# A change to a kernel

A Trainium2 kernel in Tile. Each change is traced through the code before it is run; then its result is given, and at the end why.

## The inputs

From the reference program:

~~~python
D_MODEL = 1024
BATCH = 1
SEQ = 256
DEPTH = 1
CONV_WIDTH = 512
CONV_KERNEL = 31
N_HEADS = 8
QK_NOPE_DIM = 64
QK_ROPE_DIM = 32
V_HEAD_DIM = 64
Q_LORA_RANK = 384
KV_LORA_RANK = 256
ROPE_THETA = 10000.0
Q_BLOCK = 128
QK_HEAD_DIM = QK_NOPE_DIM + QK_ROPE_DIM
MLA_WIDTH = N_HEADS * V_HEAD_DIM
D_FF = 2816
FFN_KERNEL = 3
N_BRANCHES = 2
NORM_EPS = 1e-6
IN_SPLITS = (2 * CONV_WIDTH, Q_LORA_RANK, KV_LORA_RANK, QK_ROPE_DIM, N_BRANCHES * D_MODEL)
D_IN = 2 * CONV_WIDTH + Q_LORA_RANK + KV_LORA_RANK + QK_ROPE_DIM + N_BRANCHES * D_MODEL
DEPTH_2 = 2
N_META = 16
N_MIXERS = 2
SB_HEADS = 16
SB_HEAD_DIM = D_MODEL // SB_HEADS
LRU_WIDTH = D_MODEL
LRU_BLOCKS = 8
LRU_BLOCK_DIM = LRU_WIDTH // LRU_BLOCKS
CONV_WIDTH_2 = 4
LRU_C = 8.0
D_FF_2 = 4 * D_MODEL
EPS = 1e-6
N_SB_LAYERS = (DEPTH_2 + 1) // 2
N_LRU_LAYERS = DEPTH_2 // 2
_drawn_inputs = setup_inputs
def setup_inputs(seed=0):
    out = dict(first_inputs(seed))
    for name, value in second_inputs(seed + 1).items():
        if name != "x":
            out[name + "_2"] = value
    return out
def setup_inputs(seed=0):
    import zlib
    import numpy as np
    out = dict(_drawn_inputs(seed))
    spreads = {}
    factors = {'norm1_g': 5.263,
     'conv_dw_b': 2.981,
     'conv_ln_g': 4.969,
     'conv_ln_b': 5.7,
     'b_conv_out': 3.214,
     'q_norm_g': 8.0,
     'kv_norm_g': 8.0,
     'norm2_g': 3.275,
     'ffn_dw_b': 3.198,
     'norm_mix_2': 3.075,
     'lru_conv_b_2': 24.9,
     'lru_b_rg_2': 124.831,
     'lru_b_ig_2': 29.64,
     'norm_final_2': 23.736,
     'norm_mlp_2': 4.487}
    for name, (base, spread) in spreads.items():
        noise = np.random.default_rng([zlib.crc32(name.encode()), seed]).standard_normal(out[name].shape)
        drawn = base * np.exp(spread * noise) if base else spread * noise
        out[name] = __import__('jax').numpy.asarray(drawn.astype(out[name].dtype))
    for name, factor in factors.items():
        out[name] = (out[name] * factor).astype(out[name].dtype)
    return out
~~~

## The kernel

This version passes the check below.

~~~python
from collections import deque
from contextlib import ExitStack
import numpy as np
import concourse.bass as bass
import concourse.tile as tile
from concourse import mybir
F32 = mybir.dt.float32
F32R = mybir.dt.float32r
I32 = mybir.dt.int32
AF = mybir.ActivationFunctionType
ALU = mybir.AluOpType
AX = mybir.AxisListType
EVERYWHERE = {AF.Identity, AF.Copy, AF.Square, AF.Abs, AF.Relu}
PSUM = bass.MemoryType.PSUM
P = 128
D = 1024
S = 256
NM = 16
T = S + NM
KD = D // P
EPS = 1e-6
UB = 16
HB = 8
N_RAW = 3
N_SPLIT = 6
LOOK = 4
GELU_AT = 4
Y_AT = {4: (0,), 5: (1, 2), 6: (3, 4, 5), 7: (6, 7)}
REC_GATES = {3: (0,), 4: (1,), 5: (2, 3), 6: (4,), 7: (5, 6)}
NATIVE = {"w_uq", "w_ukv", "w_g"}
NAT_GATES = (1, 5, 9, 13)
NB = (3, 3, 2, 1, 5, 14)
WARM = 5
HEADS = 8
FF = 2816
NFF = FF // P
SB_HEADS = 16
NH2 = 4096 // P
MLA_SCALE = 96.0 ** -0.5
NEG = -1e30
VEC = {}
_off = 0
for _n, _c in (("norm1_g", 8), ("conv_dw_w", 4 * 31), ("conv_dw_b", 4), ("conv_ln_g", 4),
               ("conv_ln_b", 4), ("b_conv_out", 8), ("q_norm_g", 3), ("kv_norm_g", 2),
               ("norm2_g", 8), ("ffn_dw_w", 3 * 44), ("ffn_dw_b", 44), ("norm_f_g", 8),
               ("mix0", 8), ("mix1", 8), ("mlp0", 8), ("mlp1", 8), ("lru_conv_w", 32),
               ("lru_conv_b", 8), ("lru_b_rg", 8), ("lru_b_ig", 8), ("lru_lambda", 8),
               ("norm_final", 8)):
    VEC[_n] = (_off, _c)
    _off += _c
NVEC = _off
CST = {}
_off = 0
for _n, _c in (("ident", 128), ("negtri", 128), ("comb", 128), ("mask", 432),
               ("freq", 1), ("phase", 1)):
    CST[_n] = (_off, _c)
    _off += _c
NCST = _off
def constants():
    c = np.zeros((P, NCST), np.float32)
    def put(name, a):
        o, n = CST[name]
        c[:, o:o + n] = a
    i = np.arange(P)
    put("ident", np.eye(P))
    put("negtri", -(i[:, None] >= i[None, :]).astype(np.float32))
    comb = np.zeros((P, P), np.float32)
    for r in range(64, 128):
        comb[r, 64 + (r % 32)] = 1.0
        comb[r, 96 + (r % 32)] = 1.0
    put("comb", comb)
    tri = np.where(i[:, None] >= i[None, :], NEG, 0.0)
    mask = np.zeros((P, 432))
    mask[:, 0:128] = tri
    mask[:, 272:400] = tri
    mask[:, 416:432] = tri[:, :16]
    put("mask", mask)
    inv = (1.0 / (np.float32(10000.0) ** (np.arange(0, 32, 2, dtype=np.float32) / np.float32(32)))).astype(np.float32)
    f = np.zeros(P, np.float32)
    ph = np.full(P, np.pi / 2, np.float32)
    for r in range(64, 128):
        f[r] = inv[r % 16]
    ph[96:112] = np.pi
    ph[112:128] = 0.0
    put("freq", f[:, None])
    put("phase", ph[:, None])
    return c
def cut(*sizes):
    edges = np.cumsum((0,) + sizes)
    assert edges[-1] == 8
    return [list(range(a, b)) for a, b in zip(edges, edges[1:])]
GROUPS = {
    "w_mla": cut(4, 1, 1, 1, 1), "w_co": cut(4, 1, 1, 1, 1), "w_out": cut(4, 1, 1, 1, 1),
    "w_down": cut(2, 1, 1, 1, 1, 1, 1), "sb_o": cut(5, 1, 1, 1), "down0": cut(2, 1, 1, 1, 1, 1, 1),
    "lru_out": cut(6, 1, 1), "down1": cut(2, 1, 1, 1, 1, 1, 1),
}
def weight_plan():
    plan = []
    def cols(name, c0, nk):
        for k in range(nk):
            plan.append((name, k, c0))
    def groups(name, nk):
        for ms in GROUPS[name]:
            for k in range(nk):
                for m in ms:
                    plan.append((name, k, m * P))
    for c in range(4):
        cols("w_a", (6 + 4 + c) * P, 8)
        cols("w_a", (6 + c) * P, 8)
    for m in range(6):
        cols("w_a", m * P, 8)
    for m in range(8):
        cols("w_uq", m * P, 3)
    for m in range(4):
        cols("w_ukv", m * P, 2)
    for k in range(2):
        for m in range(4):
            plan.append(("w_ukv", k, 512 + m * P))
    for m in range(16):
        cols("w_g" if m in NAT_GATES else "w_a", (14 + m) * P, 8)
    groups("w_mla", 4)
    groups("w_co", 4)
    groups("w_out", 8)
    for j in range(NFF):
        cols("w_up", j * P, 8)
        cols("w_up", FF + j * P, 8)
    groups("w_down", NFF)
    for p in range(8):
        for s in range(3):
            cols("sb_qkv", s * D + p * P, 8)
    groups("sb_o", 8)
    for m in range(NH2):
        cols("up0", m * P, 8)
    groups("down0", NH2)
    for m in range(8):
        cols("lru_in", D + m * P, 8)
    for m in range(8):
        cols("lru_in", m * P, 8)
    groups("lru_out", 8)
    for m in range(NH2):
        cols("up1", m * P, 8)
    groups("down1", NH2)
    return plan
PLAN = weight_plan()
NBLK = len(PLAN)
NU = (NBLK + UB - 1) // UB
class Stream:
    def __init__(self, nc, w_ap, raw_pool, split_pool):
        self.nc, self.w = nc, w_ap
        self.raw_pool, self.split_pool = raw_pool, split_pool
        self.raw, self.half, self.done = {}, {}, {}
        self.n_dma = self.n_half = self.pos = 0
        self.nhalf = (NBLK + HB - 1) // HB
    def dma(self):
        u = self.n_dma
        if u >= NU:
            return
        t = self.raw_pool.tile([P, UB * P], F32, tag="raw", name=f"raw{u}")
        n = min(UB, NBLK - u * UB) * P
        self.nc.sync.dma_start(out=t[:, :n], in_=self.w[u][:, :n])
        self.raw[u] = t
        self.done[u] = 0
        self.n_dma += 1
    def dma_first(self):
        t = self.raw[0] = self.raw_pool.tile([P, UB * P], F32, tag="raw", name="raw0")
        self.done[0] = 0
        self.n_dma = 1
        for o in range(0, UB * P, 512):
            self.nc.sync.dma_start(out=t[:, o:o + 512], in_=self.w[0][:, o:o + 512])
            yield
    def parts(self, h, src, n, step, what):
        hi, lo = self.half[h]
        for q in range(0, n, step):
            r = slice(q, q + step)
            if what & 1:
                self.nc.scalar.copy(out=hi[:, r], in_=src[:, r])
            if what & 2:
                self.nc.vector.tensor_tensor(out=lo[:, r], in0=src[:, r], in1=hi[:, r].bitcast(F32),
                                             op=ALU.subtract)
    def native(self, h):
        return PLAN[h * HB][0] in NATIVE
    def split(self):
        h = self.n_half
        if h >= self.nhalf or h - N_SPLIT >= self.pos // HB:
            return False
        per = UB // HB
        u = h // per
        while self.n_dma <= u:
            self.dma()
        n = min(HB, NBLK - h * HB) * P
        o = (h % per) * HB * P
        src = self.raw[u][:, o:o + n]
        if self.native(h):
            self.half[h] = (src, None)
        else:
            hi = self.split_pool.tile([P, HB * P], F32R, tag="wh", name=f"wh{h}")
            lo = self.split_pool.tile([P, HB * P], F32R, tag="wl", name=f"wl{h}")
            self.half[h] = (hi, lo)
            if h == 0:
                self.first = (src, n)
            else:
                self.parts(h, src, n, 512 if h < 2 else n, 3)
            self.done[u] += 1
        self.n_half += 1
        self.refill()
        return True
    def refill(self):
        per = UB // HB
        while self.raw:
            u = min(self.raw)
            if self.done[u] < min(per, self.nhalf - u * per):
                break
            del self.raw[u]
            self.dma()
    def ahead(self, look=LOOK):
        self.refill()
        while self.n_half < self.pos // HB + look:
            if not self.split():
                break
    def take(self, key, n=1):
        b = self.pos
        for i in range(n):
            assert PLAN[b + i] == key if n == 1 else PLAN[b + i][0] == key, (PLAN[b + i], key)
        h, o = divmod(b, HB)
        assert o + n <= HB
        while self.n_half <= h:
            assert self.split()
        hi, lo = self.half[h]
        self.pos += n
        if self.pos % HB == 0:
            del self.half[h]
            if lo is None:
                self.done[h // (UB // HB)] += 1
        r = slice(o * P, (o + n) * P)
        return hi[:, r], None if lo is None else lo[:, r]
def build(tc, wall, x_t, meta_t, pos, vec, cst, gw, out):
    nc = tc.nc
    ctx = ExitStack()
    with ctx:
        ctx.enter_context(tc.manual_schedule(engines={mybir.EngineType.PE, mybir.EngineType.SP}))
        enter = ctx.enter_context
        raw_pool = enter(tc.tile_pool(name="raw", bufs=N_RAW))
        split_pool = enter(tc.tile_pool(name="split", bufs=N_SPLIT))
        one = enter(tc.tile_pool(name="one", bufs=1))
        row = enter(tc.tile_pool(name="row", bufs=1))
        tmp = enter(tc.tile_pool(name="tmp", bufs=2))
        ps = enter(tc.tile_pool(name="ps", bufs=1, space=PSUM))
        bg = deque()
        def psum(tag, bufs):
            return ps.tile([P, 512], F32, tag="ps", bufs=8, name="ps_" + tag)
        def mm_tile():
            return psum("mm", 3)
        def t272(tag, bufs=2, dt=F32):
            return tmp.tile([P, T], dt, tag=tag, bufs=bufs, name=tag)
        vec_t = one.tile([P, NVEC], F32, name="vec_t")
        cst_t = one.tile([P, NCST], F32, name="cst_t")
        xres = one.tile([P, KD, T], F32, name="xres")
        w = Stream(nc, wall, raw_pool, split_pool)
        def v(name, i=0, n=1):
            o, _ = VEC[name]
            return vec_t[:, o + i:o + i + n]
        def c(name):
            o, n = CST[name]
            return cst_t[:, o:o + n]
        ident = c("ident")
        ones = one.tile([P, P], F32, name="ones")
        ident_r = one.tile([P, P], F32R, name="ident_r")
        nones_r = one.tile([P, P], F32R, name="nones_r")
        ntri_r = one.tile([P, P], F32R, name="ntri_r")
        mask_r = one.tile([P, 432], F32R, name="mask_r")
        def tables(name):
            i = nc.scalar.preload_act_table_set(name)
            tc.stamp_issue_order_token(i.ins, "tables")
        def act(out, in_, func, **kw):
            i = nc.scalar.activation(out=out, in_=in_, func=func, **kw)
            if func not in EVERYWHERE:
                tc.stamp_issue_order_token(i.ins, "tables")
            return i
        def operand(tag, n=KD):
            h = one.tile([P, n, T], F32R, tag=tag + "h", name=tag + "h")
            l = one.tile([P, n, T], F32R, tag=tag + "l", name=tag + "l")
            return h, l
        def split(src, hi, lo):
            nc.scalar.copy(out=hi, in_=src)
            nc.vector.tensor_tensor(out=lo, in0=src, in1=hi.bitcast(F32), op=ALU.subtract)
        def split_v(src, hi, lo):
            nc.vector.tensor_copy(hi, src)
            nc.vector.tensor_tensor(out=lo, in0=src, in1=hi.bitcast(F32), op=ALU.subtract)
        def split_g(src, g, hi, lo):
            act(out=hi, in_=src, func=AF.Identity, scale=g)
            nc.vector.scalar_tensor_tensor(out=lo, in0=src, scalar=g, in1=hi.bitcast(F32),
                                           op0=ALU.mult, op1=ALU.subtract)
        def split_c(src, k, hi, lo):
            act(out=hi, in_=src, func=AF.Identity, scale=k)
            nc.vector.scalar_tensor_tensor(out=lo, in0=src, scalar=k, in1=hi.bitcast(F32),
                                           op0=ALU.mult, op1=ALU.subtract)
        def tt(out_, a, b, op=ALU.mult):
            return nc.vector.tensor_tensor(out=out_, in0=a, in1=b, op=op)
        def stt(out_, a, s, b, op0, op1):
            return nc.vector.scalar_tensor_tensor(out=out_, in0=a, scalar=s, in1=b, op0=op0, op1=op1)
        def mm(out_, lhsT, rhs, start, stop):
            nc.tensor.matmul(out=out_, lhsT=lhsT, rhs=rhs, start=start, stop=stop,
                             skip_group_check=True)
        def product(out_, key, x, start, stop):
            wh, wl = w.take(key)
            if wl is None:
                mm(out_, wh, x, start, stop)
                return
            xh, xl = x
            mm(out_, wh, xh, start, False)
            mm(out_, wl, xh, False, False)
            mm(out_, wh, xl, False, stop)
        def linear(name, col, xs, nk, out_, n_bg=0, look=LOOK):
            w.ahead(look)
            for k in range(nk):
                product(out_, (name, k, col), xs(k), k == 0, k == nk - 1)
            w.ahead(look)
            for _ in range(min(n_bg, len(bg))):
                bg.popleft()()
        def linear_groups(name, xs, nk, n, each, between=None):
            for ms in GROUPS[name]:
                outs = {m: mm_tile() for m in ms}
                w.ahead()
                for k in range(nk):
                    if between:
                        between(ms[0], k)
                    for m in ms:
                        product(outs[m][:, :n], (name, k, m * P), xs(k), k == 0, k == nk - 1)
                    if k % 2:
                        w.ahead()
                w.ahead()
                for m in ms:
                    each(m, outs[m][:, :n])
        def sq_acc(acc, src, first, scale=1.0):
            n = src.shape[-1]
            if first:
                act(out=acc, in_=src, func=AF.Square, scale=scale)
                return
            s = t272("sq")
            act(out=s[:, :n], in_=src, func=AF.Square, scale=scale)
            tt(acc, acc, s[:, :n], ALU.add)
        def rsqrt_row(total, dst, n_feat, bias=None):
            bias = eps_t if bias is None else bias
            r = t272("rt", 1)
            n = dst.shape[-1]
            act(out=r[:, :n], in_=total, func=AF.Ln, scale=1.0 / n_feat, bias=bias)
            act(out=dst, in_=r[:, :n], func=AF.Exp, scale=-0.5)
            q = t272("sq")
            act(out=r[:, :n], in_=total, func=AF.Identity, scale=1.0 / n_feat, bias=bias)
            i = act(out=q[:, :n], in_=dst, func=AF.Square)
            tc.stamp_issue_order_token(i.ins, "tables")
            stt(q[:, :n], q[:, :n], -0.5, r[:, :n], ALU.mult, ALU.mult)
            stt(dst, q[:, :n], 1.5, dst, ALU.add, ALU.mult)
        def rms_row(acc, dst, n_feat):
            n = dst.shape[-1]
            t = psum("tr", 2)
            mm(t[:, :n], ones, acc, True, True)
            rsqrt_row(t[:, :n], dst, n_feat)
        eps_t = one.tile([P, 1], F32, name="eps_t")
        eps2_t = one.tile([P, 1], F32, name="eps2_t")
        eps_ones = one.tile([P, P], F32, name="eps_ones")
        pos_i = one.tile([P, S], I32, name="pos_i")
        R = NM
        rstd = t272("rstd", 1)
        ah, al = operand("A")
        with tc.manual_schedule(), tc.tile_pool(name="pro", bufs=1) as pro:
            nc.scalar.dma_start(out=vec_t[:, 0:8], in_=vec[:, 0:8])
            first = w.dma_first()
            for k in range(0, KD, 2):
                nc.sync.dma_start(out=xres[:, k:k + 2, R:], in_=x_t[:, k:k + 2, :])
                if k < 4:
                    next(first)
            nc.sync.dma_start(out=vec_t[:, 8:], in_=vec[:, 8:])
            for _ in first:
                pass
            w.dma()
            nc.sync.dma_start(out=cst_t, in_=cst)
            nc.sync.dma_start(out=pos_i, in_=pos)
            nc.sync.dma_start(out=xres[:, :, 0:R], in_=meta_t)
            w.dma()
            nc.vector.memset(ones, 1.0)
            nc.vector.memset(eps_t, EPS)
            nc.gpsimd.memset(eps2_t, EPS * EPS)
            nc.gpsimd.memset(eps_ones, EPS)
            warm_x = pro.tile([P, 512], F32, tag="warm", name="warm_x")
            nc.vector.memset(warm_x, 1.0)
            warm = psum("z", 2)
            for i in range(WARM):
                mm(warm, ones, warm_x, True, True)
            tables("natural_log_exp_and_others")
            sq = [pro.tile([P, 2, S], F32, tag="sq%d" % k, name="sq%d" % k) for k in range(4)]
            def x_split(k):
                split_g(xres[:, k, R:], v("norm1_g", k), ah[:, k, :S], al[:, k, :S])
            for k in range(2):
                x_split(k)
            w.split()
            w.parts(0, *w.first, 512, 3)
            for k in range(2, KD):
                x_split(k)
            w.split()
            for k in range(4):
                act(out=sq[k], in_=xres[:, 2 * k:2 * k + 2, R:], func=AF.Square)
            for k in range(1, 4):
                tt(sq[0], sq[0], sq[k], ALU.add)
            sq0 = t272("acc", 1)[:, :S]
            tt(sq0, sq[0][:, 0, :], sq[0][:, 1, :], ALU.add)
        nc.scalar.copy(out=ident_r, in_=ident)
        act(out=nones_r, in_=ones, func=AF.Identity, scale=-1.0)
        nc.scalar.copy(out=ntri_r, in_=c("negtri"))
        nc.scalar.copy(out=mask_r, in_=c("mask"))
        def xa(k):
            return ah[:, k, :S], al[:, k, :S]
        b1 = ExitStack()
        ph = b1.enter_context(tc.tile_pool(name="ph", bufs=1))
        def pt(shape, name, dt=F32, bufs=1):
            return ph.tile(shape, dt, tag=name, name=name, bufs=bufs)
        upad = pt([P, 4, S + 30], "upad")
        cacc = pt([P, 4, S], "cacc")
        t1 = pt([P, 8, S], "t1")
        t2 = pt([P, 8, S], "t2")
        qp = pt([P, HEADS, S], "qp")
        kp = pt([P, HEADS, S], "kp")
        vt = pt([P, 2, 512], "vt")
        cs = pt([P, S], "cs")
        qc = pt([P, 5, S], "qc")
        if not {"w_uq", "w_ukv"} <= NATIVE:
            qh = pt([P, 5, S], "qh", F32R)
            ql = pt([P, 5, S], "ql", F32R)
        whalf = pt([P, 4 * 31], "whalf")
        nc.gpsimd.memset(upad, 0.0)
        ang = pt([P, S], "csq")
        rnd = pt([P, S], "kvr")
        def rope_factors():
            nc.vector.tensor_copy(ang, pos_i)
            nc.vector.tensor_scalar(out=ang, in0=ang, scalar1=c("freq"), scalar2=None, op0=ALU.mult)
            nc.vector.tensor_scalar(out=rnd, in0=ang, scalar1=float(np.float32(1 / (2 * np.pi))),
                                    scalar2=12582912.0, op0=ALU.mult, op1=ALU.add)
            nc.vector.tensor_scalar(out=rnd, in0=rnd, scalar1=-12582912.0, scalar2=None, op0=ALU.add)
            c1 = 6.28125
            c2 = float(np.float32(np.floor((2 * np.pi - c1) * 2 ** 21) / 2 ** 21))
            c3 = float(np.float32(2 * np.pi - c1 - c2))
            for cc in (c1, c2, c3):
                stt(ang, rnd, -cc, ang, ALU.mult, ALU.add)
            nc.vector.tensor_scalar(out=ang, in0=ang, scalar1=c("phase"), scalar2=None, op0=ALU.add)
            nc.vector.tensor_scalar(out=rnd, in0=ang, scalar1=float(np.float32(np.pi)), scalar2=None,
                                    op0=ALU.is_gt)
            for cc in (c1, c2, c3):
                stt(ang, rnd, -cc, ang, ALU.mult, ALU.add)
            nc.vector.tensor_scalar(out=ang, in0=ang, scalar1=3.1415925, scalar2=-3.1415925,
                                    op0=ALU.min, op1=ALU.max)
            act(out=cs, in_=ang, func=AF.Sin)
        nc.vector.tensor_scalar(out=whalf, in0=v("conv_dw_w", 0, 124), scalar1=0.5, scalar2=None,
                                op0=ALU.mult)
        def paced(i):
            tc.stamp_issue_order_token(i.ins, "conv")
        def conv_tap(ch, j):
            wj = whalf[:, ch * 31 + j:ch * 31 + j + 1]
            if j == 0:
                act(out=cacc[:, ch, :], in_=upad[:, ch, 0:S], func=AF.Identity,
                                     scale=wj, bias=v("conv_dw_b", ch))
            else:
                paced(nc.vector.scalar_tensor_tensor(
                    out=cacc[:, ch, :], in0=upad[:, ch, j:j + S], scalar=wj, in1=cacc[:, ch, :],
                    op0=ALU.mult, op1=ALU.add))
        def glu(ch, tg, pv):
            stt(tg[:, :S], tg[:, :S], 1.0, pv[:, :S], ALU.add, ALU.mult)
            paced(tt(upad[:, ch, 15:15 + S], tg[:, :S], rstd[:, :S]))
            for j in range(31):
                bg.append(lambda ch=ch, j=j: conv_tap(ch, j))
        for ch in range(4):
            pg = mm_tile()
            linear("w_a", (10 + ch) * P, xa, 8, pg[:, :S], n_bg=NB[0])
            tg = t272("ta", 3)
            def gate(tg=tg, pg=pg):
                paced(tt(tg[:, :S], pg[:, :S], rstd[:, :S]))
                act(out=tg[:, :S], in_=tg[:, :S], func=AF.Tanh, scale=0.5)
            if ch == 1:
                t = psum("tr", 2)
                mm(t[:, :S], ones, sq0, True, True)
                rsqrt_row(t[:, :S], rstd[:, :S], D)
                tables("exp_and_others")
                held[2]()
                glu(0, held[0], held[1])
            if ch:
                gate()
            pv = mm_tile()
            linear("w_a", (6 + ch) * P, xa, 8, pv[:, :S], n_bg=NB[0])
            if ch == 0:
                held = (tg, pv, gate)
                continue
            glu(ch, tg, pv)
        tables("trig_and_small")
        rope_factors()
        tables("natural_log_exp_and_others")
        ssq = [psum("tr", 2), psum("tr", 2)]
        sqs = []
        def add_sq(m):
            mm(ssq[int(m >= 3)][:, :S], ones, sqs[m][:, :S], m in (0, 3), m in (2, 4))
        for m in range(5):
            p_ = mm_tile()
            linear("w_a", m * P, xa, 8, p_[:, :S], n_bg=NB[1])
            g = v("q_norm_g", m) if m < 3 else v("kv_norm_g", m - 3)
            act(out=qc[:, m, :], in_=p_[:, :S], func=AF.Identity, scale=g)
            s_ = pt([P, S], "sqq", bufs=3)
            act(out=s_, in_=p_[:, :S], func=AF.Square)
            if m < 3 and "w_uq" not in NATIVE:
                split(qc[:, m, :], qh[:, m, :], ql[:, m, :])
            if m > 1:
                add_sq(m - 2)
            sqs.append(s_)
        kr_p = mm_tile()
        linear("w_a", 5 * P, xa, 8, kr_p[:, :S], n_bg=NB[1])
        csr = pt([P, S], "csr")
        tt(csr, cs, rstd[:, :S])
        krp = pt([P, S], "krp")
        tt(krp, kr_p[:, :S], csr)
        add_sq(3)
        add_sq(4)
        csq = pt([P, S], "csq")
        kvr = pt([P, S], "kvr")
        for t, n, dst in ((ssq[0], 384, csq), (ssq[1], 256, kvr)):
            q = t272("xn")
            tt(q[:, :S], t[:, :S], rstd[:, :S])
            tt(q[:, :S], q[:, :S], rstd[:, :S])
            rsqrt_row(q[:, :S], dst, n)
        tt(csq, csq, csr)
        tt(kvr, kvr, rstd[:, :S])
        for m in range(3, 5):
            tt(qc[:, m, :], qc[:, m, :], kvr)
            if "w_ukv" not in NATIVE:
                split(qc[:, m, :], qh[:, m, :], ql[:, m, :])
        def xq(k):
            return qc[:, k, :] if "w_uq" in NATIVE else (qh[:, k, :], ql[:, k, :])
        def xkv(k):
            return qc[:, 3 + k, :] if "w_ukv" in NATIVE else (qh[:, 3 + k, :], ql[:, 3 + k, :])
        tables("exp_and_others")
        for h in range(HEADS):
            p_ = mm_tile()
            linear("w_uq", h * P, xq, 3, p_[:, :S], n_bg=NB[2])
            paced(stt(qp[:, h, :], p_[:, :S], MLA_SCALE, csq, ALU.mult, ALU.mult))
        kr2 = psum("tr", 2)
        mm(kr2[:, :S], c("comb"), krp, True, True)
        nc.scalar.copy(out=kp[64:128, :, :], in_=kr2[64:128, None, :S].to_broadcast([64, HEADS, S]))
        for m in range(4):
            p_ = mm_tile()
            linear("w_ukv", m * P, xkv, 2, p_[:, :S], n_bg=NB[3])
            nc.scalar.copy(out=kp[0:64, 2 * m, :], in_=p_[0:64, :S])
            nc.scalar.copy(out=kp[0:64, 2 * m + 1, :], in_=p_[64:128, :S])
        pv2 = [mm_tile(), mm_tile()]
        for k in range(2):
            wh, wl = w.take("w_ukv", 4)
            for a in range(2):
                ra = slice(a * P, (a + 1) * P)
                if wl is None:
                    mm(pv2[a], xkv(k)[:, ra], wh, k == 0, k == 1)
                    continue
                xh, xl = xkv(k)
                mm(pv2[a], xh[:, ra], wh, k == 0, False)
                mm(pv2[a], xh[:, ra], wl, False, False)
                mm(pv2[a], xl[:, ra], wh, False, k == 1)
        for a in range(2):
            nc.scalar.copy(out=vt[:, a, :], in_=pv2[a])
        if "w_mla" in NATIVE:
            ob = pt([P, 4, S], "ob")
        else:
            bh, bl = pt([P, 4, S], "bh", F32R), pt([P, 4, S], "bl", F32R)
        small = {}
        def scores(i):
            h, a = divmod(i, 2)
            z = psum("z", 2)
            mm(z[:, :S], qp[:, h, a * P:(a + 1) * P], kp[:, h, :], True, True)
            nmx = tmp.tile([P, 1], F32, tag="nmx", name="nmx", bufs=2)
            nc.vector.tensor_reduce(out=nmx, in_=z[:, :S], axis=AX.X, op=ALU.max, negate=True)
            sm = tmp.tile([P, 1], F32, tag="sm", name="sm", bufs=2)
            rs = tmp.tile([P, 1], F32, tag="rs", name="rs", bufs=2)
            e = t272("ta", 3)
            act(out=e[:, :S], in_=z[:, :S], func=AF.Exp, bias=nmx, accum_out=sm)
            nc.vector.reciprocal(out=rs, in_=sm)
            act(out=e[:, :S], in_=e[:, :S], func=AF.Identity, scale=rs)
            return e
        def transposes(i, e):
            h, a = divmod(i, 2)
            tr = psum("tr", 2)
            for kc in range(2):
                nc.tensor.transpose(tr[:, kc * P:(kc + 1) * P], e[:, kc * P:(kc + 1) * P], ident)
            if a == 0:
                small["pT"] = pt([P, 2, S], "pT", bufs=2)
            nc.scalar.copy(out=small["pT"][:, :, a * P:(a + 1) * P],
                           in_=tr[:, :S].rearrange("p (c q) -> p c q", c=2))
        def pv_mla(h, pT):
            hp, e = divmod(h, 2)
            if e == 0:
                small["o"] = psum("o", 1)
            o = small["o"]
            for kc in range(2):
                mm(o[64 * e:64 * e + 64, :S], vt[:, kc, h * 64:(h + 1) * 64], pT[:, kc, :],
                   kc == 0, kc == 1)
            if e == 1:
                if "w_mla" in NATIVE:
                    nc.scalar.copy(out=ob[:, hp, :], in_=o[:, :S])
                else:
                    split(o[:, :S], bh[:, hp, :], bl[:, hp, :])
        usq = pt([P, 4, S + 30], "upad")[:, :, 0:S]
        def ln_mean():
            t = psum("tr", 2)
            for k in range(4):
                mm(t[:, :S], ones, cacc[:, k, :], k == 0, k == 3)
            mu = t272("mu", 1)
            act(out=mu[:, :S], in_=t[:, :S], func=AF.Identity, scale=1.0 / 512)
            tt(cacc, cacc, mu[:, None, :S].to_broadcast([P, 4, S]), ALU.subtract)
            act(out=usq, in_=cacc, func=AF.Square)
        def ln_rest():
            t = psum("tr", 2)
            for k in range(4):
                mm(t[:, :S], ones, usq[:, k, :], k == 0, k == 3)
            tables("natural_log_exp_and_others")
            r = t272("mu", 1)
            rsqrt_row(t[:, :S], r[:, :S], 512)
            tt(cacc, cacc, r[:, None, :S].to_broadcast([P, 4, S]))
            tables("silu_and_others")
            for k in range(4):
                act(out=cacc[:, k, :], in_=cacc[:, k, :], func=AF.Silu,
                    scale=v("conv_ln_g", k), bias=v("conv_ln_b", k))
            if "w_co" not in NATIVE:
                for k in range(4):
                    split(cacc[:, k, :], uh[:, k, :], ul[:, k, :])
        es, pts = {}, {}
        if NAT_GATES:
            xg0, xg1 = pt([P, 5, S], "qh"), pt([P, 5, S], "ql")
            xg = [xg0[:, i, :] for i in range(4)] + [xg1[:, i, :] for i in range(4)]
            for k in range(KD):
                act(out=xg[k], in_=xres[:, k, R:], func=AF.Identity, scale=v("norm1_g", k))
        for i in range(18):
            if i < 16:
                es[i] = scores(i)
            if 1 <= i <= 16:
                transposes(i - 1, es.pop(i - 1))
                if i % 2 == 0:
                    pts[i // 2 - 1] = small["pT"]
            if i < 16:
                p_ = mm_tile()
                if i in NAT_GATES:
                    linear("w_g", (14 + i) * P, lambda k: xg[k], 8, p_[:, :S], n_bg=NB[4])
                else:
                    linear("w_a", (14 + i) * P, xa, 8, p_[:, :S], n_bg=NB[4])
                dst = t1[:, i, :] if i < 8 else t2[:, i - 8, :]
                paced(tt(dst, p_[:, :S], rstd[:, :S]))
                act(out=dst, in_=dst, func=AF.Tanh, scale=0.5)
            if i >= 3 and i % 2 == 1:
                h = (i - 3) // 2
                pv_mla(h, pts.pop(h))
            if i == NB[5]:
                while bg:
                    bg.popleft()()
                ln_mean()
            if i == 16:
                uh, ul = pt([P, 5, S], "qh", F32R), pt([P, 5, S], "ql", F32R)
                ln_rest()
        mh, ml = ph.tile([P, 8, S], F32R, tag="kp", name="mh"), ph.tile([P, 8, S], F32R, tag="qp", name="ml")
        def mla_each(m, p_):
            stt(t2[:, m, :], t2[:, m, :], 1.0, p_, ALU.add, ALU.mult)
        def co_each(m, p_):
            y = t272("xn")
            act(out=y[:, :S], in_=p_, func=AF.Identity, bias=v("b_conv_out", m))
            stt(y[:, :S], t1[:, m, :], 1.0, y[:, :S], ALU.add, ALU.mult)
            tt(t2[:, m, :], t2[:, m, :], y[:, :S], ALU.add)
            split_c(t2[:, m, :], 0.5, mh[:, m, :], ml[:, m, :])
        def out_each(m, p_):
            tt(xres[:, m, R:], xres[:, m, R:], p_, ALU.add)
            split_g(xres[:, m, R:], v("norm2_g", m), ah[:, m, :S], al[:, m, :S])
            sq_acc(acc[:, :S], xres[:, m, R:], m == 0)
        linear_groups("w_mla", (lambda k: ob[:, k, :]) if "w_mla" in NATIVE
                      else (lambda k: (bh[:, k, :], bl[:, k, :])), 4, S, mla_each)
        linear_groups("w_co", (lambda k: cacc[:, k, :]) if "w_co" in NATIVE
                      else (lambda k: (uh[:, k, :], ul[:, k, :])), 4, S, co_each)
        acc = t272("acc", 1)
        ah, al = operand("A")
        linear_groups("w_out", lambda k: (mh[:, k, :], ml[:, k, :]), 8, S, out_each)
        b1.close()
        tables("natural_log_exp_and_others")
        rstd = t272("rstd", 1)
        b2 = ExitStack()
        ph = b2.enter_context(tc.tile_pool(name="ph2", bufs=1))
        hh, hl = pt([P, NFF, S], "hh", F32R), pt([P, NFF, S], "hl", F32R)
        for j in range(NFF):
            ts_ = []
            for half in range(2):
                i = half * NFF + j
                p_ = mm_tile()
                linear("w_up", i * P, xa, 8, p_[:, :S])
                if i == 0:
                    rms_row(acc[:, :S], rstd[:, :S], D)
                    tables("silu_and_others")
                q = t272("xn")
                tt(q[:, :S], p_[:, :S], rstd[:, :S])
                t = t272("tb" if half else "ta", 2 if half else 3)
                act(out=t[:, :S], in_=q[:, :S], func=AF.Identity,
                    scale=v("ffn_dw_w", 44 + i), bias=v("ffn_dw_b", i))
                stt(t[:, 1:S], q[:, 0:S - 1], v("ffn_dw_w", i), t[:, 1:S], ALU.mult, ALU.add)
                stt(t[:, 0:S - 1], q[:, 1:S], v("ffn_dw_w", 88 + i), t[:, 0:S - 1], ALU.mult, ALU.add)
                ts_.append(t)
                if half == 0:
                    act(out=t[:, :S], in_=t[:, :S], func=AF.Silu)
            tt(ts_[0][:, :S], ts_[0][:, :S], ts_[1][:, :S])
            split(ts_[0][:, :S], hh[:, j, :S], hl[:, j, :S])
        gg = one.tile([P, 8], F32, name="gg")
        tt(gg, v("norm_f_g", 0, 8), v("mix0", 0, 8))
        ah, al = operand("A")
        acc1 = t272("acc", 1)
        nc.gpsimd.memset(acc1[:, :R], 8.0 * (1.0 - EPS))
        acc2 = t272("acc2", 1)
        for m in range(8):
            split_g(xres[:, m, :R], v("mix0", m), ah[:, m, :R], al[:, m, :R])
            s = t272("sq")
            if m == 0:
                act(out=acc2[:, :R], in_=xres[:, m, :R], func=AF.Square)
            else:
                act(out=s[:, :R], in_=xres[:, m, :R], func=AF.Square)
                tt(acc2[:, :R], acc2[:, :R], s[:, :R], ALU.add)
        def ffn_each(m, p_):
            xm = xres[:, m, R:]
            tt(xm, xm, p_, ALU.add)
            split_g(xm, gg[:, m:m + 1], ah[:, m, R:], al[:, m, R:])
            sq_acc(acc1[:, R:], xm, m == 0)
            sq_acc(acc2[:, R:], xm, m == 0, scale=v("norm_f_g", m))
        linear_groups("w_down", lambda k: (hh[:, k, :S], hl[:, k, :S]), NFF, S, ffn_each)
        b2.close()
        tables("natural_log_exp_and_others")
        r1 = row.tile([P, T], F32, tag="r1", name="r1")
        fac = row.tile([P, T], F32, tag="fac", name="fac")
        def first_rows():
            t = psum("tr", 2)
            mm(t[:, :T], ones, acc2, True, False)
            mm(t[:, :T], eps_ones, acc1, False, True)
            rsqrt_row(t[:, :T], fac, D, bias=eps2_t)
            t = psum("tr", 2)
            mm(t[:, :S], ones, acc1[:, R:], True, True)
            rsqrt_row(t[:, :S], r1[:, R:], D)
        for m in range(8):
            bg.append(lambda m=m: stt(xres[:, m, R:], xres[:, m, R:], v("norm_f_g", m), r1[:, R:],
                                      ALU.mult, ALU.mult))
        b3 = ExitStack()
        ph = b3.enter_context(tc.tile_pool(name="ph3", bufs=1))
        bh, bl = pt([P, KD, T], "bh", F32R), pt([P, KD, T], "bl", F32R)
        def xat(k):
            return ah[:, k, :], al[:, k, :]
        NZ = 432
        st = {}
        def proj(s, p):
            p_ = mm_tile()
            linear("sb_qkv", s * D + p * P, xat, 8, p_[:, :T], n_bg=1 if p else 0)
            if s == p == 0:
                first_rows()
            if s == 0:
                q = pt([P, T], "q", bufs=2)
                stt(q, p_[:, :T], 0.125, fac, ALU.mult, ALU.mult)
            else:
                q = pt([P, 384], "kv%d" % s, bufs=2)
                nc.gpsimd.memset(q[:, T:], 0.0)
                tt(q[:, :T], p_[:, :T], fac)
            st[s, p] = q
        def stage_z(p):
            q, k = st.pop((0, p)), st.pop((1, p))
            for e in range(2):
                r = slice(64 * e, 64 * e + 64)
                z = psum("z", 2)
                mm(z[:, 0:T], k[r, 0:128], q[r, :], True, False)
                mm(z[:, T:T + 144], k[r, 128:256], q[r, 128:T], False, False)
                mm(z[:, T + 144:NZ], k[r, 256:384], q[r, 256:T], False, False)
                mm(z[:, :NZ], ident_r, mask_r, False, False)
                ab = pt([P, NZ], "ab", bufs=2)
                act(out=ab, in_=z[:, :NZ], func=AF.Abs)
                act(out=ab, in_=ab, func=AF.Exp, scale=-1.0)
                act(out=ab, in_=ab, func=AF.Ln, bias=1.0)
                stt(ab, z[:, :NZ], 0.0, ab, ALU.max, ALU.add)
                sh = pt([P, NZ], "sh", F32R, bufs=2)
                sl = pt([P, NZ], "sl", F32R, bufs=2)
                split_v(ab, sh, sl)
                st["z", 2 * p + e] = (z, sh, sl)
        def stage_a(p):
            vT = st.pop((2, p))
            tr = psum("tr", 2)
            for kc in range(3):
                nc.tensor.transpose(tr[:, kc * P:(kc + 1) * P], vT[:, kc * P:(kc + 1) * P], ident)
            vv = pt([P, 3, P], "vv", bufs=2)
            nc.vector.tensor_copy(vv, tr[:, :384].rearrange("p (c d) -> p c d", c=3))
            st["v", p] = vv
            for e in range(2):
                z, sh, sl = st.pop(("z", 2 * p + e))
                for s_ in (sh, sl):
                    mm(z[:, :NZ], ntri_r, s_, False, False)
                    mm(z[:, 128:T], nones_r, s_[:, T:T + 144], False, False)
                    mm(z[:, 224:512].rearrange("p (g c) -> p g c", c=144)[:, :, 32:48], nones_r,
                       s_[:, None, T + 144:NZ].to_broadcast([P, 2, 16]), False, s_ is sl)
                wt = pt([P, NZ], "wt", bufs=4)
                act(out=wt, in_=z[:, :NZ], func=AF.Exp)
                st["w", 2 * p + e] = wt
        def stage_o(p):
            vv = st.pop(("v", p))
            o = psum("o", 1)
            for e in range(2):
                wt = st.pop(("w", 2 * p + e))
                rr = slice(64 * e, 64 * e + 64)
                mm(o[rr, :T], vv[:, 0, rr], wt[:, 0:T], True, False)
                mm(o[rr, 128:T], vv[:, 1, rr], wt[:, T:T + 144], False, False)
                mm(o[rr, 256:T], vv[:, 2, rr], wt[:, T + 144:NZ], False, True)
            split(o[:, :T], bh[:, p, :], bl[:, p, :])
        for p in range(8):
            proj(0, p)
            if p >= 1:
                stage_z(p - 1)
            if p >= 2:
                stage_o(p - 2)
            proj(1, p)
            proj(2, p)
            if p >= 1:
                stage_a(p - 1)
        stage_z(7)
        stage_o(6)
        ah, al = operand("A")
        acc = t272("acc", 1)
        def residual(m, p_, g, n0=0):
            xm = xres[:, m, n0:]
            tt(xm, xm, p_[:, :T - n0], ALU.add)
            split_g(xm, g, ah[:, m, n0:], al[:, m, n0:])
            sq_acc(acc[:, n0:], xm, m == 0)
        def last_heads(m, k):
            if m == 0 and k == 2:
                stage_a(7)
            if m == 0 and k == 6:
                stage_o(7)
        linear_groups("sb_o", lambda k: (bh[:, k, :], bl[:, k, :]), 8, T,
                      lambda m, p_: residual(m, p_, v("mlp0", m)), last_heads)
        b3.close()
        def mlp(tag, n0, g_next, last=False):
            nonlocal ah, al, acc, ph
            stk = ExitStack()
            ph = stk.enter_context(tc.tile_pool(name="ph" + tag, bufs=1))
            hh, hl = pt([P, NH2, T], "hh", F32R), pt([P, NH2, T], "hl", F32R)
            r2 = row.tile([P, T], F32, tag="r2", name="r2")
            def row_fn():
                t = psum("tr", 2)
                n = T - n0
                mm(t[:, :n], ones, acc[:, n0:], True, True)
                s = t272("rt", 1)
                nc.vector.tensor_scalar(out=s[:, :n], in0=t[:, :n], scalar1=1.0 / D, scalar2=EPS,
                                        op0=ALU.mult, op1=ALU.add)
                nc.vector.reciprocal(out=r2[:, n0:], in_=s[:, :n])
            n = T - n0
            for m in range(NH2):
                p_ = mm_tile()
                linear("up" + tag, m * P, lambda k: (ah[:, k, n0:], al[:, k, n0:]), 8, p_[:, :n])
                if m == 0:
                    row_fn()
                r = t272("ta", 3)
                act(out=r[:, :n], in_=p_[:, :n], func=AF.Relu)
                s = t272("tb")
                act(out=s[:, :n], in_=r[:, :n], func=AF.Square)
                split(s[:, :n], hh[:, m, :n], hl[:, m, :n])
            if not last:
                ah, al = operand("A")
            else:
                tables("sqrt_and_others")
                total = psum("tr", 2)
                outs = [psum("z", 2) for _ in range(4)]
            acc = t272("acc", 1)
            def each(m, p_):
                y = t272("xn")
                tt(y[:, :n], p_, r2[:, n0:])
                if not last:
                    residual(m, y, v(g_next, m), n0)
                    return
                xm = xres[:, m, n0:]
                tt(xm, xm, y[:, :n], ALU.add)
                gx = gxs[m] = t272("ta", 3)
                if m < 7:
                    sq_acc(acc[:, n0:], xm, m == 0)
                    act(out=gx[:, :n], in_=xm, func=AF.Identity, scale=v("norm_final", m))
                    return
                sq = t272("sq")
                act(out=sq[:, :n], in_=xm, func=AF.Square)
                nc.vector.tensor_scalar(out=gx[:, :n], in0=xm, scalar1=v("norm_final", m), scalar2=None,
                                        op0=ALU.mult)
                for i in sorted(gxs)[:-1]:
                    finish(i, outs)
                for a in range(2):
                    mm(total[:, a:a + 1], acc[:, n0 + a * P:n0 + (a + 1) * P], ones[:, 0:1], a == 0, False)
                for a in range(2):
                    mm(total[:, a:a + 1], sq[:, a * P:(a + 1) * P], ones[:, 0:1], False, a == 1)
            def done(m, k):
                if last and k == 10:
                    for i in sorted(gxs):
                        finish(i, outs)
            linear_groups("down" + tag, lambda k: (hh[:, k, :n], hl[:, k, :n]), NH2, n, each, done)
            stk.close()
            if last:
                fin = enter(tc.tile_pool(name="fin", bufs=1))
                rs = tmp.tile([P, 2], F32, tag="rs2", name="rs2", bufs=1)
                act(out=rs, in_=total[:, 0:2], func=AF.Sqrt, scale=1.0 / D, bias=eps_t)
                finish(7, outs)
                nc.vector.reciprocal(out=rs, in_=rs)
                for a in range(2):
                    for e in range(2):
                        o = fin.tile([P, 512], F32, tag="out", name="out_t", bufs=4)
                        src = outs[2 * a + e]
                        if e:
                            act(out=o, in_=src, func=AF.Identity, scale=rs[:, a:a + 1])
                        else:
                            nc.vector.tensor_scalar(out=o, in0=src, scalar1=rs[:, a:a + 1], scalar2=None,
                                                    op0=ALU.mult)
                        eng = nc.scalar if e else nc.sync
                        eng.dma_start(out=out[a * P:(a + 1) * P, e * 512:(e + 1) * 512], in_=o)
        gxs = {}
        def finish(m, outs):
            gx = gxs.pop(m)
            for a in range(2):
                o = outs[2 * a + m // 4]
                nc.tensor.transpose(o[:, (m % 4) * P:(m % 4 + 1) * P], gx[:, a * P:(a + 1) * P], ident)
        lam8 = one.tile([P, 8], F32, name="lam8")
        lam16 = one.tile([P, 8], F32, name="lam16")
        l1, l2, l3 = (one.tile([P, 8], F32, name="l%d" % i) for i in range(3))
        act(out=l1, in_=v("lru_lambda", 0, 8), func=AF.Abs)
        act(out=l1, in_=l1, func=AF.Exp, scale=-1.0)
        nc.vector.tensor_scalar(out=l2, in0=l1, scalar1=2.0, scalar2=None, op0=ALU.add)
        nc.vector.reciprocal(out=l2, in_=l2)
        tt(l1, l1, l2)
        tt(l2, l1, l1)
        nc.vector.memset(l3, 1.0 / 17)
        for d in (15, 13, 11, 9, 7, 5, 3, 1):
            tt(l3, l3, l2)
            nc.vector.tensor_scalar(out=l3, in0=l3, scalar1=1.0 / d, scalar2=None, op0=ALU.add)
        tt(l3, l3, l1)
        nc.vector.tensor_scalar(out=l2, in0=v("lru_lambda", 0, 8), scalar1=-1.0, scalar2=0.0,
                                op0=ALU.mult, op1=ALU.max)
        stt(l3, l3, 2.0, l2, ALU.mult, ALU.add)
        nc.vector.tensor_scalar(out=lam8, in0=l3, scalar1=-4.0, scalar2=None, op0=ALU.mult)
        nc.vector.tensor_scalar(out=lam16, in0=l3, scalar1=-8.0, scalar2=None, op0=ALU.mult)
        mlp("0", 0, "mix1")
        b4 = ExitStack()
        ph = b4.enter_context(tc.tile_pool(name="ph4", bufs=1))
        fac = row.tile([P, T], F32, tag="fac", name="fac")
        gw_t = pt([P, 8, 2, P], "gw_t")
        nc.gpsimd.dma_start(out=gw_t, in_=gw)
        th = pt([P, 8, T], "th")
        iu = pt([P, 8, T], "iu")
        gt = pt([P, 8, S], "gt")
        qd = pt([P, 8, T], "qd")
        us = {}
        def rec(m):
            p_ = mm_tile()
            linear("lru_in", D + m * P, xat2, 8, p_[:, :T])
            if m == 0:
                rms_row(acc, fac, D)
            rp = pt([P, T + 3], "rp", bufs=2)
            nc.gpsimd.memset(rp[:, 0:3], 0.0)
            tt(rp[:, 3:], p_[:, :T], fac)
            u = pt([P, T], "u", bufs=5)
            act(out=u, in_=rp[:, 3:], func=AF.Identity,
                                 scale=v("lru_conv_w", 24 + m), bias=v("lru_conv_b", m))
            for j in range(3):
                stt(u, rp[:, j:j + T], v("lru_conv_w", 8 * j + m), u, ALU.mult, ALU.add)
            us[m] = u
        def xat2(k):
            return ah[:, k, :], al[:, k, :]
        def gates(m):
            u = us.pop(m)
            res = []
            for e, b in enumerate(("lru_b_rg", "lru_b_ig")):
                z = psum("z", 2)
                mm(z[:, :T], gw_t[:, m, e, :], u, True, True)
                g = t272("tb") if e else qd[:, m, :]
                act(out=g, in_=z[:, :T], func=AF.Sigmoid, bias=v(b, m))
                res.append(g)
            r, i_ = res
            act(out=th[:, m, :], in_=r, func=AF.Tanh, scale=lam8[:, m:m + 1])
            tt(iu[:, m, :], i_, u)
        def gate_in(m):
            p_ = mm_tile()
            linear("lru_in", m * P, lambda k: (ah[:, k, R:], al[:, k, R:]), 8, p_[:, :S])
            tt(gt[:, m, :], p_[:, :S], fac[:, R:])
        for m in range(8):
            rec(m)
            if m == 0:
                tables("sigmoid_and_others")
            for i in REC_GATES.get(m, ()):
                gates(i)
        bh, bl = pt([P, KD, S], "bh", F32R), pt([P, KD, S], "bl", F32R)
        def decay(m):
            act(out=qd[:, m, :], in_=qd[:, m, :], func=AF.Exp, scale=lam16[:, m:m + 1])
        def scan(m):
            stt(th[:, m, :], qd[:, m, :], 1.0, th[:, m, :], ALU.add, ALU.mult)
            tt(iu[:, m, :], iu[:, m, :], th[:, m, :])
            nc.vector.tensor_tensor_scan(out=iu[:, m, :], data0=qd[:, m, :], data1=iu[:, m, :],
                                         initial=0.0, op0=ALU.mult, op1=ALU.add)
        def gelu(m):
            act(out=gt[:, m, :], in_=gt[:, m, :], func=AF.Gelu_apprx_tanh)
        for m in range(8):
            gate_in(m)
            if m == 0:
                gates(7)
            if m == 1:
                tables("sqrt_and_others")
                act(out=th, in_=th, func=AF.Sqrt, scale=-1.0)
                tables("exp_and_others")
                for i in range(8):
                    decay(i)
                    scan(i)
            if m == GELU_AT:
                tables("gelu_apprx_tanh_and_others")
                for i in range(m):
                    gelu(i)
            if m >= GELU_AT:
                gelu(m)
            for i in Y_AT.get(m, ()):
                tt(gt[:, i, :], gt[:, i, :], iu[:, i, R:])
                split(gt[:, i, :], bh[:, i, :], bl[:, i, :])
        tables("natural_log_exp_and_others")
        ah, al = operand("A")
        acc = t272("acc", 1)
        linear_groups("lru_out", lambda k: (bh[:, k, :], bl[:, k, :]), 8, S,
                      lambda m, p_: residual(m, p_, v("mlp1", m), R))
        b4.close()
        mlp("1", R, None, last=True)
        assert w.pos == NBLK
def kernel(**inputs):
    import concourse.bacc as _bacc
    import concourse.tile as _tile
    from concourse.bass_utils import run_bass_kernel_spmd as _run
    a = {k: np.asarray(x) for k, x in inputs.items()}
    w_in = a["w_in"][0]
    kr = w_in[:, 1664:1696]
    ks = np.concatenate([kr[:, 16:], kr[:, :16]], axis=1)
    uq = a["w_uq"][0].reshape(384, HEADS, 96)
    ukv = a["w_ukv"][0].reshape(256, HEADS, 128)
    mats = {
        "w_a": np.concatenate([w_in[:, 1024:1664], kr, ks, kr, ks, w_in[:, :1024], w_in[:, 1696:]], axis=1),
        "w_g": None,
        "w_uq": np.concatenate([uq, uq[:, :, 80:96], uq[:, :, 64:80]], axis=2).reshape(384, 1024),
        "w_ukv": np.concatenate([ukv[:, :, :64].reshape(256, 512), ukv[:, :, 64:].reshape(256, 512)], axis=1),
        "w_mla": a["w_mla_out"][0], "w_co": a["w_conv_out"][0], "w_out": a["w_out"][0],
        "w_up": a["w_ffn_up"][0], "w_down": a["w_ffn_down"][0],
        "sb_qkv": a["sb_w_qkv_2"][0], "sb_o": a["sb_w_o_2"][0],
        "up0": a["mlp_w_up_2"][0], "down0": a["mlp_w_down_2"][0],
        "up1": a["mlp_w_up_2"][1], "down1": a["mlp_w_down_2"][1],
        "lru_in": a["lru_w_in_2"][0], "lru_out": a["lru_w_out_2"][0],
    }
    mats["w_g"] = mats["w_a"]
    wall = np.zeros((NU, P, UB * P), np.float32)
    for i, (name, k, col) in enumerate(PLAN):
        u, o = divmod(i, UB)
        wall[u, :, o * P:(o + 1) * P] = mats[name][k * P:(k + 1) * P, col:col + P]
    vecs = np.zeros((P, NVEC), np.float32)
    def put(name, arr):
        o, n = VEC[name]
        vecs[:, o:o + n] = arr.reshape(n, P).T
    put("conv_dw_w", a["conv_dw_w"][0].reshape(31, 4, P).transpose(1, 0, 2))
    for n in ("norm1_g", "conv_dw_b", "conv_ln_g", "conv_ln_b", "b_conv_out", "q_norm_g", "kv_norm_g",
              "norm2_g", "ffn_dw_w", "ffn_dw_b", "norm_f_g"):
        put(n, a[n])
    for i in range(2):
        put("mix%d" % i, a["norm_mix_2"][i])
        put("mlp%d" % i, a["norm_mlp_2"][i])
    for n in ("lru_conv_w", "lru_conv_b", "lru_b_rg", "lru_b_ig", "lru_lambda", "norm_final"):
        put(n, a[n + "_2"])
    arrays = {
        "wall": wall,
        "x_t": np.ascontiguousarray(a["x"][0].T.reshape(KD, P, S).transpose(1, 0, 2)),
        "meta_t": np.ascontiguousarray(a["meta_tokens_2"].T.reshape(KD, P, NM).transpose(1, 0, 2)),
        "pos": np.ascontiguousarray(np.broadcast_to(a["positions"].reshape(1, S), (P, S))),
        "vec": vecs,
        "cst": constants(),
        "gw": np.ascontiguousarray(np.stack([a["lru_w_rg_2"][0], a["lru_w_ig_2"][0]]).transpose(2, 1, 0, 3)),
    }
    nc = _bacc.Bacc("TRN2", target_bir_lowering=False, num_devices=1)
    args = [nc.dram_tensor(n, x.shape, mybir.dt.from_np(x.dtype), kind="ExternalInput").ap()
            for n, x in arrays.items()]
    o = nc.dram_tensor("out_t", (S, D), F32, kind="ExternalOutput").ap()
    with _tile.TileContext(nc) as tc:
        build(tc, *args, o)
    r = _run(nc, [arrays], core_ids=[0])
    return np.ascontiguousarray(r.results[0]["out_t"]).reshape(1, S, D)
~~~

## The check

Each version is built for the chip and then run in the instruction-level simulator with its race detector on. The run must end, and the outputs must be finite and agree with the reference within bounds. A version can fail by a data race, a semaphore race, a deadlock, NaN or inf, wrong values, a read of memory that it has not written, or a refusal by the build. The simulator fills memory that was never written with NaN and refuses most reads of bytes that still belong to an earlier tile. Tile gives a tile its slot at its first write; tiles of one tag take their slots in the order in which the code first writes them, while other ready work may be reordered; a deadlock over slots is found when the kernel is built. The race detector takes semaphore waits and drains, with what follows from them, as order. Queue order serves between TensorE's matmuls and transposes, except in the row-tile case below; on another engine it does not order a compute instruction's write after an earlier compute instruction's read, whatever the distance. It also counts as data races, when nothing orders them, two engines on one PSUM bank and 32-partition quadrant, reads included; two matmuls from different row tiles of one tiling mode into one bank and quadrant; and two Pool instructions in which different Q7 cores both read or both write the same 16 partitions, the cores being counted from each operand's start partition. A wait on an engine's compute instruction covers its earlier compute instructions. Most reads of SBUF or PSUM bytes last written under another tensor's name are refused, padding included.

## Change 1, to the kernel above

~~~diff
--- before.py
+++ after.py
@@ -31,6 +31,7 @@
 NAT_GATES = (1, 5, 9, 13)
 NB = (3, 3, 2, 1, 5, 14)
 WARM = 5
+AHEAD = 1
 HEADS = 8
 FF = 2816
 NFF = FF // P
@@ -630,9 +631,11 @@
             xg = [xg0[:, i, :] for i in range(4)] + [xg1[:, i, :] for i in range(4)]
             for k in range(KD):
                 act(out=xg[k], in_=xres[:, k, R:], func=AF.Identity, scale=v("norm1_g", k))
+        for i in range(AHEAD):
+            es[i] = scores(i)
         for i in range(18):
-            if i < 16:
-                es[i] = scores(i)
+            if i + AHEAD < 16:
+                es[i + AHEAD] = scores(i + AHEAD)
             if 1 <= i <= 16:
                 transposes(i - 1, es.pop(i - 1))
                 if i % 2 == 0:
@@ -764,10 +767,10 @@
             for e in range(2):
                 r = slice(64 * e, 64 * e + 64)
                 z = psum("z", 2)
-                mm(z[:, 0:T], k[r, 0:128], q[r, :], True, False)
+                mm(z[:, :NZ], ident_r, mask_r, True, False)
+                mm(z[:, 0:T], k[r, 0:128], q[r, :], False, False)
                 mm(z[:, T:T + 144], k[r, 128:256], q[r, 128:T], False, False)
-                mm(z[:, T + 144:NZ], k[r, 256:384], q[r, 256:T], False, False)
-                mm(z[:, :NZ], ident_r, mask_r, False, False)
+                mm(z[0:NM, T + 144:NZ], k[r, 256:T], q[r, 256:T], False, False)
                 ab = pt([P, NZ], "ab", bufs=2)
                 act(out=ab, in_=z[:, :NZ], func=AF.Abs)
                 act(out=ab, in_=ab, func=AF.Exp, scale=-1.0)
~~~

### Trace

1. The hunks, in order.
- Hunk 1 adds the constant `AHEAD = 1`.
- Hunk 2 issues `scores(0)` before the loop and `scores(i + 1)` in trip i for i = 0..14. It touches SBUF tag "ta" (bufs 3), tags "nmx", "sm", "rs" (bufs 2), and PSUM tag "ps" (bufs 8).
- Hunk 3, in `stage_z`, moves the mask matmul first with `start=True` over `z[:, :432]`, clears `start` on the first score matmul, and narrows the third to `z[0:16, 416:432]` with `lhsT = k[r, 256:272]`.

2. Hunk 2, bookkeeping of `es`. Before the loop: `es[0]`. Trip 0 adds `es[1]` and pops nothing. Trip 1 adds `es[2]` and pops `es[0]`. Trip 8 adds `es[9]` and pops `es[7]`. Trip 14 adds `es[15]` and pops `es[13]`. Trip 15 adds nothing, since 16 < 16 is false, and pops `es[14]`. Trip 16 pops `es[15]`. All 16 are made once and popped once.

3. Slots of "ta": `e = t272("ta", 3)`. Does a fourth tile become live? At the first write of e(i+1), `act(out=e[:, :S], ... func=AF.Exp ...)` in trip i, two others are live: e(i-1), read by `transposes(i - 1, ...)` later in the same trip, and e(i). That makes three live tiles in three slots. The slot that e(i+1) takes belonged to e(i-2), whose last reader is `nc.tensor.transpose` in trip i-1. On the PE that transpose stands before the `z` matmul of scores(i+1), so no cycle forms. Other users of "ta" inside the loop: `conv_tap`, `ln_mean` ("mu") and `ln_rest` ("mu", "rt", "sq") take none. The earlier `tg` tiles end in `glu`, well before. The fit is exact.

4. Tags "nmx", "sm", "rs". Each is written and read within one `scores` call: `bias=nmx`, `reciprocal(out=rs, in_=sm)`, `scale=rs`. Their lifetime does not grow with `AHEAD`, so two slots still serve.

5. PSUM: every `psum()` call uses one tag with `bufs=8`. Order of first writes: z0 | trip 0: z1, p0 | trip 1: z2, tr0, p1 | trip 2: z3, tr1, p2 | trip 3: z4, tr2, p3, o0 | trip 4: z5, tr3, p4 | trip 5: z6, tr4, p5, then `pv_mla(1)` writes o0 again and `split` reads it. Only o is long-lived. Six tiles are first written between o0's first write and its last matmul, fewer than the seven that even strict rotation would permit. Late case: o3 is first written in trip 15 and last in trip 17, with tr14, then tr15 and the `ln_rest` tile. tr14 precedes o3 in trip 15, so only tr15 and the `ln_rest` tile lie between. For o2 (trips 11 to 13) the count is again six. `ln_mean`'s tile in trip 14 falls after o2 ends. Each z is released by the reduce and the Exp of its own call, which need nothing later on the PE.

6. Inputs of the early `scores(0)`. It reads `qp[:, 0, 0:128]` and `kp[:, 0, :]`. `qp` is written by the `w_uq` loop. `kp[64:128]` and `kp[0:64]` are written by the scalar copies. All stand above, and the call was already the next thing traced after the `xg` loop. The table order: the last Exp now comes in trip 14, under `exp_and_others`, and the first switch is in `ln_rest` at trip 16. Tanh in trip 15 remains before it.

7. Hunk 3, written-bits. The Trainium skill, page "PSUM — Partial Sum Buffer", states that a first matmul clears the bits over the whole bank on the quadrants it writes, and that later ones add where a bit is set and overwrite where it is clear. `mm(z[:, :NZ], ident_r, mask_r, True, False)` has M = 128 and writes columns 0:432, so all four quadrants are cleared and then set on 0:432. Its data is the mask: 0 or -1e30.
- `z[:, 0:272]` adds k[0:128]·q.
- `z[:, 272:416]` adds k[128:256]·q[128:272], 144 columns on both sides.
- `z[0:16, 416:432]` adds: `k[r, 256:272]` is [64, 16], `q[r, 256:272]` is [64, 16], output [16, 16]. The shapes agree, and the output starts at partition 0.
Each adds onto a set bit. The sum is the same as before, mask plus score.

8. Partitions 16:128 of columns 416:432. Before, they received k[256+j]·q with `nc.gpsimd.memset(q[:, T:], 0.0)` supplying zero columns, so 0 plus mask. Now they hold the mask alone. `mask[:, 416:432] = tri[:, :16]` has NEG where row >= column, and for rows 16..127 and columns 0..15 that holds everywhere. Same value, -1e30, and written by the mask matmul, so `act(out=ab, in_=z[:, :NZ], func=AF.Abs)` reads no unwritten byte. The page warns that inactive partitions 16:32 of a written quadrant get the bit set with data untouched; those bits are already set and the data is the mask. In `stage_a`, `ntri_r` and `nones_r` matmuls add onto 0:432, 128:272, and 256:272 with 400:416, all set. The rounding is unchanged: -1e30 absorbs the score in either order.

9. Row tiles. Is there a pair of matmuls from different row tiles of one tiling mode into one bank and quadrant? The mask matmul contracts over 128 rows. The three score matmuls contract over 64 rows and all use the same `r` within one z: rows 0:64 for e = 0, 64:128 for e = 1. The narrowed matmul changes the column extent only and keeps the row tile of its two neighbours. e = 0 and e = 1 each call `psum("z", 2)`, and both tiles are live until `stage_a`, so they sit in different banks. On the PE, the narrowed matmul of e = 0 is followed by the full-array mask matmul of e = 1, into another bank. The mask matmul and a 64-row matmul into one bank differ in tiling mode, so the check's rule does not name them, and queue order serves.

10. Legality and readers. `ident_r` and `mask_r` are F32R in SBUF, written by `nc.scalar.copy` in the prologue; only `start` changed. The narrowed matmul has fp32 SBUF operands both starting at partition 0 or 64, and a PSUM output at partition 0. The Trainium skill, page "TensorE: Matmul & The Clock Gate", requires the tile position to match those start partitions, at 0, 32, 64 or 96, which these meet. The memset of `k[:, 272:384]` now has no reader. It is still a write to tile "kv1", disjoint from `tt(q[:, :T], ...)`; `vT` keeps its own memset and reader. The ScalarE and VectorE reads of z are the same lines as before, ordered after the last matmul by the tile's dependency tracking.

11. Weighing. No slot cycle in the `AHEAD` loop: "ta" holds exactly three live tiles, and PSUM stays under eight. The values of z are unchanged. The riskiest new access is the accumulation into `z[0:NM, T + 144:NZ]`, with partitions 16:128 left alone; it is closed by `mm(z[:, :NZ], ident_r, mask_r, True, False)` writing all 128 partitions first. A residual risk is the builder's handling of a 64-row, 16-column fp32 matmul, which the printed lines do not show. The version should pass.

Verdict before the run: it passes the check (chance of passing: 85 in 100).

### Result

The version passed the check.

## Why change 1 passed

A near version read memory that it had not written, or went out of bounds:

~~~text
RuntimeError: Attempt to read data for psum tensor ps_z_4875 (id: 171) accessed memory that's partially uninitialized
~~~

From that version to this one:

~~~diff
--- before.py
+++ after.py
@@ -768,8 +768,8 @@
                 r = slice(64 * e, 64 * e + 64)
                 z = psum("z", 2)
-                mm(z[:, 0:T], k[r, 0:128], q[r, :], True, False)
+                mm(z[:, :NZ], ident_r, mask_r, True, False)
+                mm(z[:, 0:T], k[r, 0:128], q[r, :], False, False)
                 mm(z[:, T:T + 144], k[r, 128:256], q[r, 128:T], False, False)
                 mm(z[0:NM, T + 144:NZ], k[r, 256:T], q[r, 256:T], False, False)
-                mm(z[:, :NZ], ident_r, mask_r, False, False)
                 ab = pt([P, NZ], "ab", bufs=2)
                 act(out=ab, in_=z[:, :NZ], func=AF.Abs)
~~~

The weak place is `z[16:128, 416:432]` in `stage_z`. The narrowed `mm(z[0:NM, T + 144:NZ], k[r, 256:T], q[r, 256:T], False, False)` writes partitions 0:16 only. The near version has that line but keeps the mask matmul last, with `start` False.

There, the first matmul writes columns 0:272 and the second 272:416. Partitions 16:128 of columns 416:432 (112 × 16 elements) are still unwritten when `mm(z[:, :NZ], ident_r, mask_r, False, False)` accumulates over 0:432. The message names a partly uninitialized read of `ps_z_4875` but no instruction; this matmul is the likely one. In the original kernel, `k[r, 256:384]` with its zeroed columns wrote all 128 partitions.

Deciding rule, from the message: bytes read from a PSUM tile must already be written. `mm(z[:, :NZ], ident_r, mask_r, True, False)` writes all 128 × 432 first, so each score matmul adds onto written data.

The Trainium skill, page "PSUM — Partial Sum Buffer", agrees only in part. In the near version partitions 32:128 have clear bits and would be overwritten harmlessly. Partitions 16:32 get their bit set with data untouched, so the mask would add onto stale bytes (not run on a chip).

In the `AHEAD` loop, three `e` tiles fit the three "ta" slots.

The trace in hindsight. The forecast was right. Steps 7 and 8 decided it: they followed the mask matmul with `start=True` over all 128 partitions and columns 0:432, and showed that partitions 16:128 of 416:432 are written before any read. The near version's message confirms that this was the real risk.



Step 10 rested in part on Tile's dependency tracking, and step 11 on the builder's handling of the narrowed matmul; neither is printed. The result settles that the build accepts the 64-row, 16-column fp32 matmul, that the three-slot fit of "ta" in step 3 forms no cycle, and that the race detector raises nothing on step 9's row tiles. It settles nothing about the chip.

To carry over. When a matmul in a PSUM accumulation group is narrowed to fewer partitions or columns, list the elements it no longer writes, and check that they are written before any later matmul adds onto them (it adds where the bit is set and overwrites where it is clear) or an engine reads them.
